# A change to a kernel

A Trainium2 kernel in raw Bass. Each change is traced through the code before it is run; then its result is given, and at the end why.

## The inputs

From the reference program:

~~~python
D_MODEL = 1024
BATCH = 1
SEQ = 256
DEPTH = 1
N_MEM = 256
MIX_WIDTH = D_MODEL
ML_HEADS = 4
ML_WIDTH = MIX_WIDTH // 2
ML_HEAD_DIM = ML_WIDTH // ML_HEADS
ML_CHUNK = 64
ML_CONV = 4
SWA_HEAD_DIM = 64
SWA_WIDTH = MIX_WIDTH - ML_WIDTH
SWA_HEADS = SWA_WIDTH // SWA_HEAD_DIM
SWA_KV_HEADS = SWA_HEADS // 4
SWA_GROUP = SWA_HEADS // SWA_KV_HEADS
SWA_KV_WIDTH = SWA_KV_HEADS * SWA_HEAD_DIM
WINDOW = 128
BLOCK = 128
REL_BUCKETS = 32
REL_MAX_DIST = 128
XA_HEADS = 4
XA_HEAD_DIM = D_MODEL // XA_HEADS
D_FF = 256 * ((8 * D_MODEL // 3 + 255) // 256)
FFN_CONV = 3
ALPHA = (2.0 * DEPTH) ** 0.25
BETA = (8.0 * DEPTH) ** -0.25
EPS = 1e-5
IN_SPLITS = (2 * ML_WIDTH, 3 * ML_WIDTH, 4 * ML_WIDTH, 4 * ML_WIDTH + ML_HEADS, 4 * ML_WIDTH + 2 * ML_HEADS, 4 * ML_WIDTH + 2 * ML_HEADS + SWA_WIDTH, 4 * ML_WIDTH + 2 * ML_HEADS + SWA_WIDTH + SWA_KV_WIDTH)
N_IN = IN_SPLITS[-1] + SWA_KV_WIDTH
f32 = jnp.float32
SC_WIDTH = D_MODEL // 4
SC_GROUPS = 4
SC_KERNEL = 3
def setup_inputs(seed=0):
    out = dict(first_inputs(seed))
    for name, value in second_inputs(seed + 1).items():
        if name != "x":
            out[name + "_2"] = value
    return out
def setup_inputs(seed=0):
    import zlib
    import numpy as np
    out = dict(_drawn_inputs(seed))
    spreads = {}
    factors = {'ml_conv_b': 8.0,
     'ml_i_bias': 42.468,
     'ml_norm_g': 4.99,
     'swa_sinks': 8.0,
     'ffn_conv_b': 5.156,
     'ssm_conv_b_2': 8.0,
     'ssm_d_2': 4.127,
     'ssm_norm_w_2': 5.217}
    for name, (base, spread) in spreads.items():
        noise = np.random.default_rng([zlib.crc32(name.encode()), seed]).standard_normal(out[name].shape)
        drawn = base * np.exp(spread * noise) if base else spread * noise
        out[name] = __import__('jax').numpy.asarray(drawn.astype(out[name].dtype))
    for name, factor in factors.items():
        out[name] = (out[name] * factor).astype(out[name].dtype)
    return out
~~~

## The kernel

This version passes the check below. Parts that the changes do not touch are left out, as marked.

~~~python
from contextlib import ExitStack
import numpy as np
import concourse.bass as bass
from concourse import mybir
F32 = mybir.dt.float32
F32R = mybir.dt.float32r
ALU = mybir.AluOpType
ACT = mybir.ActivationFunctionType
AX = mybir.AxisListType.X
T = 256
ALPHA = 2.0 ** 0.25
LN_EPS = 1e-5
# ... lines 13 to 19 left out
def _vec_layout():
    at = 0
    for name, n in (("ml_conv_w", 32), ("ml_conv_b", 8), ("ml_norm_g", 4), ("ln1_g", 8), ("ln1_b", 8),
                    ("ln2_g", 8), ("ln2_b", 8), ("ln3_g", 8), ("ln3_b", 8), ("ffn_conv_w", 132),
# ... lines 24 to 26 left out
                    ("w_dt", 64), ("ib", 1), ("fb", 1), ("dtb", 1), ("alog", 1), ("rel", 128)):
# ... lines 28 to 31 left out
CON = {"ident": 0, "mneg": 128, "mstrict": 256, "tri": 384, "ones": 512, "o128": 640, "o256": 768,
       "o1024": 896}
NC_ = 897
class Queue:
    def __init__(self, sem):
        self.sem, self.n, self.todo, self.seen = sem, 0, [], {}
    def wait(self, *tokens):
        need = {}
        for t in tokens:
            if t is not None:
                k = id(t[0])
                if t[1] > self.seen.get(k, 0) and t[1] > need.get(k, (None, 0))[1]:
                    need[k] = t
        for k, (sem, v) in need.items():
            self.seen[k] = v
            self.todo.append(lambda e, s=sem, v=v: e.wait_ge(s, v))
    def do(self, fn, *tokens, inc=True):
        self.wait(*tokens)
        if not inc:
            self.todo.append(fn)
            return None
        self.n += 1
        self.todo.append(lambda e: fn(e).then_inc(self.sem, 1))
        return (self.sem, self.n)
    def now(self):
        return (self.sem, self.n)
class Bank:
    def __init__(self, ap):
        self.ap, self.free, self.held = ap, [], False
class Banks:
    def __init__(self, banks):
        self.banks, self.i = banks, 0
    def get(self):
        while True:
            b = self.banks[self.i % len(self.banks)]
            self.i += 1
            if not b.held:
                return b
def build(nc, A, out):
    with ExitStack() as ctx:
# ... lines 72 to 75 left out
        PE, AC, DV, SP, GP = (Queue(sem(n)) for n in ("s_pe", "s_act", "s_dve", "s_sp", "s_pool"))
        con = sb("con", NC_)
# ... lines 78 to 81 left out
        X = sb("X", 2048)[:, :].rearrange("p (k t) -> p k t", t=T)
# ... lines 83 to 87 left out
        HIL = sb("HIL", 22 * T, F32R)[:, :].rearrange("p (k t) -> p k t", t=T)
# ... lines 89 to 92 left out
        SMALL = sb("small", 448)
        CB = sb("cb", 1024)
        bk = [Bank(ctx.enter_context(nc.psum_tensor(f"ps{i}", [128, 512], F32))[:, :]) for i in range(8)]
        lin, att = Banks(bk[0:3]), Banks(bk[3:8])
# ... lines 97 to 105 left out
        def C(name, n=128, p=128):
            return con[0:p, CON[name]:CON[name] + n]
        def V(name, i=0, n=1, p=128):
            return vec[0:p, VEC[name] + i:VEC[name] + i + n]
        def act(o, i, f, *w, **kw):
            return AC.do(lambda e: e.activation(o, i, f, **kw), *w)
        def tt(o, a, b, op, *w):
            return DV.do(lambda e: e.tensor_tensor(o, a, b, op), *w)
        def ts(o, a, s1, s2, op0, op1, *w):
            if op1 is None:
                return DV.do(lambda e: e.tensor_scalar(o, a, s1, None, op0), *w)
            return DV.do(lambda e: e.tensor_scalar(o, a, s1, s2, op0, op1), *w)
        def stt(o, a, s, b, op0, op1, *w):
            return DV.do(lambda e: e.scalar_tensor_tensor(out=o, in0=a, scalar=s, in1=b, op0=op0, op1=op1), *w)
        def copy(o, i, *w):
            return DV.do(lambda e: e.tensor_copy(o, i), *w)
        def recip(o, i, *w):
            return DV.do(lambda e: e.reciprocal(o, i), *w)
        def rstd(o, v, eps, *w):
            t = ts(o, v, eps, None, ALU.add, None, *w)
            return t, recip(o, o, act(o, o, ACT.Sqrt, t))
        def mm(o, l, r, *w, start=True, stop=True, inc=False):
            return PE.do(lambda e: e.matmul(o, l, r, start=start, stop=stop, skip_group_check=True), *w, inc=inc)
        def tr(o, i, ident, *w, inc=False):
            return PE.do(lambda e: e.transpose(o, i, ident), *w, inc=inc)
        nsem = [0]
        def dma(o, i, *w, s=None, q=None):
# ... lines 133 to 137 left out
            q.todo.append(lambda e: e.dma_start(o, i).then_inc(s, 16))
            return (s, 16)
        xT = A["xT"].rearrange("(k p) t -> p k t", p=128)
# ... lines 141 to 144 left out
        def add_mod(n):
            for _ in range(n):
                if mods:
                    g = mods.pop(0)
                    plan.append((("mod", g), A["mod_wT"][g * 128:(g + 1) * 128, :], 0, None))
# ... lines 150 to 152 left out
        def add(key, w, c0, kt, mod=0, spread=False):
            for k0 in range(0, kt, HALF):
                n = min(HALF, kt - k0)
                plan.append(((key, k0), plain(w, c0, k0, n), n, True))
                if spread and mod:
                    add_mod(1)
                    mod -= 1
            add_mod(mod)
        def add2(key, w, c0, key1, w1, c1, kt=8, mod=0):
            for k0 in range(0, kt, HALF):
                plan.append(((key, k0), plain(w, c0, k0, HALF), HALF, True))
                plan.append(((key1, k0), plain(w1, c1, k0, HALF), HALF, True))
            add_mod(mod)
        def add_wide(key, w, c0, kt, mod=0):
            for k0 in range(0, kt, 2):
                part = (slice(0, 128), slice(0, 2), slice(0, 512),
                        w[k0 * 128:(k0 + 2) * 128, c0:c0 + 512].rearrange("(k p) c -> p k c", p=128))
                plan.append(((key, k0), [part], 2, "wide"))
            add_mod(mod)
        w_in, w_out, w2 = A["w_in"], A["w_out"], A["w_in_2"]
        for c in range(4):
            add(("qk", c), w_in, 256 * c, 8, mod=min(c, 1))
        add_wide(("v", 0), w_in, 1024, 8, mod=2)
        add(("o", 0), w_in, 1536, 8, mod=0)
        add(("skv", 0), w_in, 2568, 8, mod=0)
        for c in range(2):
            for k0 in (0, 4):
                parts = [(slice(0, 128), slice(0, 4), slice(128 * g, 128 * g + 128),
                          w_in[k0 * 128:(k0 + 4) * 128, 2056 + 256 * g + 128 * c:2056 + 256 * g + 128 * c + 128]
                          .rearrange("(k p) c -> p k c", p=128)) for g in range(2)]
                plan.append(((("sq", c), k0), parts, 4, "pairs"))
        add(("o", 1), w_in, 1792, 8, mod=0)
        for k0 in (0, 4):
# ... lines 186 to 194 stand in the diff
                      w_out[512 + 256 * g:768 + 256 * g, 256 * c:256 * c + 256]
                      .rearrange("(j p) c -> p j c", p=64)) for g in range(2)]
            plan.append(((("wout", c), 4), parts, 4, True))
            add_mod(int(c < 3))
        add2(("xq", 0), A["xa_wq"], 0, ("xq", 1), A["xa_wq"], 256, mod=1)
        for c in (2, 3):
            add(("xq", c), A["xa_wq"], 256 * c, 8, mod=1)
        for c in range(4):
            add(("xo", c), A["xa_wo"], 256 * c, 8)
        for c in range(11):
            if c == 0:
                add2(("up", 0), A["ffn_w_up"], 0, ("up", 11), A["ffn_w_up"], 2816)
                continue
            add(("up", c), A["ffn_w_up"], 256 * c, 8)
            add(("up", 11 + c), A["ffn_w_up"], 2816 + 256 * c, 8)
        for c in range(4):
            add(("down", c), A["ffn_w_down"], 256 * c, 22, mod=2 - c % 2, spread=True)
        P2 = {"scb": 0, "scc": 256, "scx": 512, "q": 768, "k": 1024, "v": 1280, "z0": 1536, "z1": 1792,
              "xs0": 2048, "xs1": 2304, "bc": 2560}
# ... lines 214 to 225 stand in the diff
                add(("gl", 10 + c), w2, 2824 + 256 * (10 + c), 8)
        for c in range(4):
            add(("yc", c), A["w_ssm_out"], 256 * c, 4)
        add2(("wo", 0), A["w_o"], 0, ("wo", 1), A["w_o"], 256)
        for c in (2, 3):
            add(("wo", c), A["w_o"], 256 * c, 8)
        assert mods[0] >= 40, mods
        for c in range(11):
            if c == 0:
                add2(("fi", 0), A["w_ffn_in"], 0, ("fi", 11), A["w_ffn_in"], 2816)
                continue
            add(("fi", c), A["w_ffn_in"], 256 * c, 8, mod=1)
            add(("fi", 11 + c), A["w_ffn_in"], 2816 + 256 * c, 8)
        for c in range(4):
            add(("fo", c), A["w_ffn_out"], 256 * c, 22)
# ... lines 241 to 267 left out
        t_vec = dma(vec[:, :], A["vecs"])
        t_con = dma(con[:, :], A["consts"])
        t_cb = dma(CB[:, :], bass.AP(tensor=A["c"].tensor, offset=0, ap=[[0, 128], [1, 1024]]))
        MOD = SMALL[:, 168:424]
        GM = MOD[:, 72:104]
        def mod_step(g, w, t):
            col = MOD[:, g:g + 1]
            return DV.do(lambda e: e.scalar_tensor_tensor(out=w, in0=w, scalar=1.0, in1=CB[:, :], op0=ALU.mult,
# ... lines 276 to 333 left out
        class Inp:
            def __init__(self, hi, lo):
                self.hi, self.lo, self.tok, self.free = hi, lo, {}, []
            def put(self, k, n, src, *w):
# ... lines 338 to 340 left out
                for j in range(k, k + n):
                    self.tok[j] = (a, b)
                return b
        def three(o, lh, ll, rh, rl, start, stop, low=None):
            mm(o, lh, rh, start=start, stop=False)
            a, b = (ll, rh), (lh, rl)
            mm(o, *a, start=False, stop=False)
            PE.wait(low)
            return PE.do(lambda e: e.matmul(o, *b, start=False, stop=stop, skip_group_check=True), inc=stop)
# ... lines 350 to 357 left out
        def linears_g(keys, kt, x, outs=None):
            bs = [lin.get() for _ in keys]
# ... lines 360 to 366 left out
            for k0 in range(0, kt, HALF):
                n = min(HALF, kt - k0)
                ws = [weights(key, k0) for key in keys]
                for k in range(n):
                    kk = k0 + k
                    last = kk == kt - 1
                    for c, (h, hi, lo, ta, tb) in enumerate(ws):
                        PE.wait(ta, tb, x.tok[kk][0])
                        if oo[c][0][1] == "t":
                            PE.wait(x.tok[kk][1])
                        for o, kind, *rest in oo[c]:
                            if kind == "f":
                                cv = rest[0]
                                done[c] = three(o, cv(hi, k), cv(lo, k), x.hi[:, kk, :], x.lo[:, kk, :], first[c], last,
                                                x.tok[kk][1])
# ... lines 382 to 386 left out
                        if k == n - 1:
                            if not last:
                                fn = PE.todo.pop()
                                hfree[h] = [PE.do(fn)]
# ... lines 391 to 395 left out
        def wide_g(key, kt, x):
            bs = [lin.get() for _ in range(2)]
            done = [None] * 2
            for k0 in range(0, kt, 2):
                h, hi, lo, ta, tb = weights(key, k0)
                for k in range(2):
                    kk = k0 + k
                    PE.wait(ta, tb, *x.tok[kk])
# ... lines 404 to 408 left out
                hfree[h] = [PE.do(PE.todo.pop()) if done[1] is None else done[1]]
# ... lines 410 to 412 left out
        class Late(Inp):
# ... lines 414 to 416 left out
            def put_scaled(self, k, src, g, *w):
                a = act(self.hi[:, k, 0:T], src, ACT.Copy, *w, *self.free, scale=g)
                self.tok[k] = (a, stt(self.lo[:, k, 0:T], src, g, self.hi[:, k, 0:T].bitcast(F32), ALU.mult, ALU.subtract,
# ... lines 420 to 425 left out
        def late_g(keys, x):
            bs = []
            for c in range(len(keys)):
                bs.append([])
                for p in (lin, att):
                    bs[c].append(p.get())
                    bs[c][-1].held = True
            done = [None] * len(keys)
            PE.wait(*x.ext)
            for k0 in (0, HALF):
                ws = [weights(key, k0) for key in keys]
                for k in range(HALF):
                    kk = k0 + k
                    for c, (h, hi, lo, ta, tb) in enumerate(ws):
                        PE.wait(ta, tb, x.tok[kk][0])
                        for j, b in enumerate(bs[c]):
# ... lines 442 to 444 left out
                            done[c] = three(b.ap[:, 0:T + x.n], hi[:, k, cs], lo[:, k, cs], x.hi[:, kk, 0:T + x.n],
                                            x.lo[:, kk, 0:T + x.n], kk == 0, kk == 7, x.tok[kk][1])
                        if k == HALF - 1:
                            hfree[h] = [done[c] if kk == 7 else PE.do(PE.todo.pop())]
# ... lines 449 to 451 left out
        def steps_of(g, n):
            for _ in range(n):
                next(g)
# ... lines 455 to 466 left out
        def split(name, *w):
            src, hi, lo = vec[:, VEC[name]:VEC[name] + 64], HIH[:, 20, 0:64], HIL[:, 20, 0:64]
            a = act(hi, src, ACT.Copy, t_vec, *w)
            b = tt(lo, src, hi.bitcast(F32), ALU.subtract, a, *w)
            return (*(v.rearrange("p (k c) -> p k c", c=8) for v in (hi, lo)), (a, b))
# ... lines 472 to 495 left out
        UC = SMALL[:, 0:8].rearrange("p (m h) -> p m h", m=2)
# ... lines 497 to 515 left out
        wh, wl, tw = split("w_if")
        silu = None
        for c in range(4):
# ... lines 519 to 526 left out
            if c == 1:
                g = lin.get()
                PE.wait(*g.free, *tw)
# ... lines 530 to 604 left out
        b.free = [t_uc, t_em]
# ... lines 606 to 611 left out
        def mlstm(hp):
            AR, EM, DN = ml_arenas[hp]
# ... lines 614 to 625 left out
            tw = None
            for h in range(2):
                act(AR[:, h, 0:256], AR[:, h, 0:256], ACT.Exp, a3, t_uc, *fr, scale=-1.0, bias=UC[:, 0, h0 + h:h0 + h + 1])
                tw = act(AR[:, h, 256:384], AR[:, h, 256:384], ACT.Exp, scale=-1.0, bias=UC[:, 1, h0 + h:h0 + h + 1])
# ... lines 630 to 750 left out
        def swa_end(bo):
            for n in range(2):
                tq = copy(SQT[:, :, n * 128:(n + 1) * 128], bo[n].ap.rearrange("p (j q) -> p j q", j=4), got["att", 0], got["att", 1])
                bo[n].free, bo[n].held = [tq], False
# ... lines 755 to 766 left out
        fr = [PE.now(), DV.now(), AC.now()]
        bo = [att.get(), att.get()]
        for b in bo:
            b.held = True
# ... lines 771 to 774 left out
        def resid(c, b, t, alpha=ALPHA):
            xc = X[:, 2 * c:2 * c + 2, :]
            t = stt(xc, xc, alpha, wide2(b.ap), ALU.mult, ALU.add, t, t_x)
# ... lines 778 to 783 left out
        DG = st[:, 2:4, :].rearrange("p a (m n) -> p a m n", m=2)
        SN = SMALL[:, 424:436]
        o1024 = con[:, CON["o1024"]:CON["o1024"] + 1]
        def preload(fn):
            act(SN[0:1, 11:12], con[0:1, CON["ones"]:CON["ones"] + 1], fn, t_con)
        def part(a, q, i, *w):
            b, n = stb["b"].ap, stb["n"]
            for which, v in ((0, a), (1, q)):
# ... lines 792 to 794 left out
                for m in range(2):
                    col = (2 * which + m) * n + i
                    t = mm(b[:, col:col + 1], v[:, m * 128:(m + 1) * 128], o1024, inc=m == 1)
            return t
        def open_stats(n):
            stb["b"], stb["n"] = att.get(), n
# ... lines 801 to 829 left out
        def diag(v, i):
            return tt(DG[:, i, :, :], C("ident").unsqueeze(1).to_broadcast([128, 2, 128]),
                      v.unsqueeze(2).to_broadcast([128, 2, 128]), ALU.mult, DV.now(), t_con, *dgf[i])
        def spread(v, i):
            t = diag(v, i)
            b = att.get()
            t = mm(b.ap[:, 0:T], C("ones"), DG[:, i, :, :].rearrange("p m n -> p (m n)"), t, *b.free, inc=True)
            dgf[i] = [t]
            return b, t
        dgf = [[], []]
        def finish(mean, eps, t):
# ... lines 841 to 846 left out
            a = DV.do(lambda e: e.tensor_reduce(SN[:, lo:4], b.ap[:, lo * n:4 * n].rearrange("p (c i) -> p c i", i=n), AX,
                                                ALU.add), t)
            b.free = [a]
            if mean:
                a = tt(SN[:, 8:10], SN[:, 0:2], SN[:, 0:2], ALU.mult, a)
                a = stt(SN[:, 2:4], SN[:, 2:4], eps, SN[:, 8:10], ALU.add, ALU.subtract, a)
                a = ts(SN[:, 2:4], SN[:, 2:4], eps, None, ALU.max, None, a)
            else:
                a = ts(SN[:, 2:4], SN[:, 2:4], eps, None, ALU.add, None, a)
# ... lines 856 to 866 left out
        def apply(bm, br, src, dst, gcol, bcol, inp, *w, dfree=None, square=None, ready=None):
            br, tr_ = br
            pend, held, fin = None, [], {}
            def tail(u, a, h):
                k, n = u
                d = dst(k, n)
                for i in range(n):
                    if inp is not None:
                        x = ts(d[:, i, :], d[:, i, :], gcol(k + i), bcol(k + i), ALU.mult, ALU.add, a, t_vec, h)
                    else:
                        x = act(d[:, i, :], d[:, i, :], ACT.Identity, a, t_vec, scale=gcol(k + i), bias=bcol(k + i))
# ... lines 878 to 881 left out
                for i in range(n):
                    inp.tok[k + i] = (h, x)
# ... lines 884 to 886 left out
            for k, n in UNITS:
                d = dst(k, n)
# ... lines 889 to 897 left out
                if inp is not None:
                    for i in range(n):
                        h = act(inp.hi[:, k + i, :], d[:, i, :], ACT.Identity, t, t_vec, *inp.free,
                                scale=gcol(k + i), bias=bcol(k + i))
                else:
                    h = square(k, n, d, t)
                if inp is None:
                    held.append(((k, n), t, h))
# ... lines 906 to 912 left out
            for p in held[:3]:
                tail(*p)
            sqp["rest"] = [lambda p=p: tail(*p) for p in held[3:]]
            return fin
        def layer_norm(gn, bn, inp, t, square=None):
            bm, br = finish(True, LN_EPS, t)
            xs = lambda k, n: X[:, k:k + n, :]
            return apply(bm, br, xs, xs, lambda k: V(gn, k), lambda k: V(bn, k), inp, square=square)
# ... lines 921 to 925 left out
        x1.free = [PE.now()]
# ... lines 927 to 931 left out
        SX = SMALL[:, 40:168]
        ph = [PE.now(), DV.now(), AC.now()]
        tqc = []
        two = linears([("xq", 0), ("xq", 1)], 8, x1)
        for c in range(4):
            b, t = two[c] if c < 2 else linear(("xq", c), 8, x1)
            tqc.append(copy(QC[:, 2 * c:2 * c + 2, :], wide2(b.ap), t, *ph))
            b.free = [tqc[-1]]
        oc = Inp(INH, INL)
        oc.free = [PE.now()]
        OCF = fat(8)
        def xattn():
# ... lines 944 to 947 left out
            for i in range(6):
                if i < 4:
                    h = i
                    b = att.get()
                    PE.wait(*b.free, tqc[h], *t_kc)
                    for n in range(2):
                        for d in range(2):
                            t = mm(b.ap[:, n * T:(n + 1) * T], QC[:, 2 * h + d, n * 128:(n + 1) * 128], KC[:, 2 * h + d, :],
                                   start=d == 0, stop=d == 1, inc=(n == 1 and d == 1))
                    mxx, nmx, rsx = (SX[:, 32 * h + 2 * k:32 * h + 2 * k + 2] for k in range(3))
                    t = DV.do(lambda e, b=b, mxx=mxx: e.tensor_reduce(mxx, wide2(b.ap), AX, ALU.max), t, *ph)
                    t = ts(nmx, mxx, -0.0625, None, ALU.mult, None, t)
                    for n in range(2):
                        te = act(PX[:, h % 2, n, :], b.ap[:, n * T:(n + 1) * T], ACT.Exp, t, *pf[h % 2], *ph, scale=0.0625,
                                 bias=nmx[:, n:n + 1], accum_out=rsx[:, n:n + 1])
                    b.free = [te]
                    t = recip(rsx, rsx, te)
                    for n in range(2):
                        t2_ = ts(PX[:, h % 2, n, :], PX[:, h % 2, n, :], rsx[:, n:n + 1], None, ALU.mult, None, t)
                    lg[h] = t2_
                if 1 <= i < 5:
                    h = i - 1
                    b = att.get()
                    PE.wait(*b.free, lg[h])
                    for m in range(2):
                        for n in range(2):
                            t = tr(b.ap[:, m * T + n * 128:m * T + n * 128 + 128], PX[:, h % 2, n, m * 128:m * 128 + 128],
                                   C("ident"), inc=(m == 1 and n == 1))
# ... lines 976 to 978 left out
                if i >= 2:
                    h = i - 2
                    b = att.get()
                    PE.wait(*b.free, pr[h])
                    for d in range(2):
                        for m in range(2):
                            t = mm(b.ap[:, d * T:(d + 1) * T], VC[:, m, h * 256 + d * 128:h * 256 + d * 128 + 128],
                                   PY[:, h % 2, m, :], start=m == 0, stop=m == 1, inc=(d == 1 and m == 1))
                    yf[h % 2] = [t]
                    t = copy(OCF[:, 2 * h:2 * h + 2, :], wide2(b.ap), t, *ph)
                    b.free = [t]
                    oc.put(2 * h, 2, OCF[:, 2 * h:2 * h + 2, :], t)
                yield
        for _ in xattn():
            pass
        for c in range(4):
            b, t = linear(("xo", c), 8, oc)
            t = resid(c, b, t)
            t = stats(c, X[:, 2 * c:2 * c + 2, :], t, True)
# ... lines 998 to 1003 stand in the diff
        GB = [fat(2) for _ in range(NG)]
        gfree = [[PE.now(), DV.now(), AC.now()] for _ in range(NG)]
        hid = Inp(HIH, HIL)
        hid.free = [PE.now()]
        two = linears([("up", 0), ("up", 11)], 8, x2)
        late = None
        def hid_mul(c, tgl, tc):
            return c, tt(GA[c % NG], GA[c % NG], GB[c % NG], ALU.mult, tgl, *tc)
        def hid_put(c, t):
            gfree[c % NG] = [hid.put(2 * c, 2, GA[c % NG], t)]
        for c in range(11):
            s = c % NG
            b, t = linear(("up", c), 8, x2) if c else two[0]
# ... lines 1017 to 1022 left out
            tc2 = conv2(GB[s], b.ap, 3, "ffn_conv_w", "ffn_conv_b", 44, 22 + 2 * c, t, *gfree[s])
            b.free = tc2
            late = (c, act(GA[s], GA[s], ACT.Gelu_apprx_tanh, *tc), tc2)
        hid_put(*hid_mul(*late))
        def fold():
            if sqp["fold"]:
                p, h = sqp["fold"]
                if p == 0:
                    open_stats(4)
                v = SQ[:, p % 2, 0:T]
                t = tt(v, v, SQ[:, p % 2, T:2 * T], ALU.add, h)
                sqp["t"] = part(None, v, p, None, t)
                sqf[p % 2] = [sqp["t"]]
                sqp["fold"] = None
# ... lines 1037 to 1060 stand in the diff
        xg.vector(1, BG.unsqueeze(2), t_gg)
        xg.vector(2, MOD[:, 0:8].unsqueeze(2).to_broadcast([128, 8, 2]), t_gg)
        at[0] = base + 12
        A1, A2 = fa(1), fa(1)
        QGA, QGT = fat(2), fat(2)
        HB = fat(8)
        ph = [PE.now(), DV.now(), AC.now()]
        sb3 = att.get()
        sb3.held = True
# ... lines 1070 to 1078 stand in the diff
            t = resid(c, b, t)
            xc = X[:, 2 * c:2 * c + 2, :]
            sq = SQ[:, int(c > 0), :].rearrange("p (b t) -> p b t", t=T)
            qg = QGT if c else QGA
            q = act(sq, xc, ACT.Square, t, *sqf[int(c > 0)])
            for i in range(2):
                g = act(qg[:, i, :], xc[:, i, :], ACT.Square, t, t_g, *ph, scale=V("ln3_g", 2 * c + i))
            if c < 3:
                for i in range(2):
                    k = 2 * c + i
                    for dst, co in ((A1, G2), (A2, GBN)):
                        if k:
                            t_a = stt(dst, X[:, k, :], co[:, k:k + 1], dst, ALU.mult, ALU.add, t, DV.now())
                        else:
                            t_a = ts(dst, X[:, k, :], co[:, k:k + 1], None, ALU.mult, None, t, t_cs, *ph)
# ... lines 1094 to 1106 left out
            for k in (2 * c, 2 * c + 1):
                xg.put_scaled(k, X[:, k, :], GG[:, k:k + 1], t, t_gg)
        def sums():
            PE.wait(*sb3.free, t_q, t_m, t_s, t_a, t_con)
            for m in range(2):
                col(m, 0, 1, st[:, 0, :], o1024, m == 0, False)
                col(m, 1, 1, A1, ones1, False, False)
                col(m, 2, 1, A2, ones1, False, False)
# ... lines 1115 to 1117 left out
            for m in range(2):
                for i in range(2):
                    col(m, 0, 3, X[:, 6 + i, :], MV[:, i, :], False, False)
# ... lines 1121 to 1127 left out
        def rows3(t):
            y = CH[:, 0:10].rearrange("p (m j) -> p m j", j=5)
            m_, q_, b_, e_, p_ = (y[:, :, j] for j in range(5))
            mm2, r, r2, s0 = (CH[:, 10 + 2 * i:12 + 2 * i] for i in range(4))
            a = copy(y, Y3, t)
            sb3.free, sb3.held = [a], False
            a = tt(mm2, m_, m_, ALU.mult, a)
            a = stt(e_, e_, LN_EPS, mm2, ALU.add, ALU.subtract, a)
            a = ts(e_, e_, LN_EPS, None, ALU.max, None, a)
# ... lines 1137 to 1139 left out
            c = stt(p_, q_, -2.0, p_, ALU.mult, ALU.add, c)
            c = stt(p_, mm2, CST[:, 0:1], p_, ALU.mult, ALU.add, c)
            d = stt(b_, m_, CST[:, 1:2], b_, ALU.mult, ALU.subtract)
# ... lines 1143 to 1145 left out
            c = stt(p_, b_, -2.0, p_, ALU.mult, ALU.add, c, d)
            c = tt(p_, p_, r, ALU.mult, c)
            c = ts(p_, p_, CST[:, 2:3], RMS_EPS, ALU.add, ALU.add, c)
            a = ts(p_, p_, RMS_EPS, None, ALU.max, None, c)
            a = act(s0, p_, ACT.Sqrt, a)
            recip(r2, s0, a)
            return tm, tr_, r2
        MB, RB = st[:, 0, :], st[:, 1, :]
        def rows_out(ts_):
            b = att.get()
            PE.wait(*b.free)
            for i in range(2):
                t = mm(b.ap[:, i * T:(i + 1) * T], C("ones"), DG[:, i, :, :].rearrange("p m n -> p (m n)"), ts_[i], inc=i == 1)
            dgf[0] = dgf[1] = [t]
            t = act(st[:, 0:2, :], wide2(b.ap), ACT.Copy, t)
            b.free = [t]
# ... lines 1162 to 1167 stand in the diff
        tm, tr_, r2 = rows3(t_sum)
# ... lines 1169 to 1188 stand in the diff
            vs = [FR[:, 66 + 6 * i + 3 * j:69 + 6 * i + 3 * j] for j in range(2)]
            for j, b in enumerate(bs):
                a = copy(vs[j], b.ap[:, T:T + 3], t)
                a = stt(dst[:, j, :], MB, vs[j][:, 0:1], b.ap[:, 0:T], ALU.mult, ALU.subtract, a, t_rows, *ph)
                b.free, b.held = [a], False
            return vs, tt(dst, dst, over(RB, 2), ALU.mult, a)
        def settle(vs, a, dst):
            for j in range(2):
                a = stt(dst[:, j, :], dst[:, j, :], vs[j][:, 1:2], R2, ALU.subtract, ALU.mult, a, t_r2)
                t = act(dst[:, j, :], dst[:, j, :], ACT.Identity, a, scale=-1.0, bias=vs[j][:, 2:3])
            return t
        def h1_put(c):
            k = 2 * c
            d = HB[:, k:k + 2, :]
            a = tt(d, X[:, k:k + 2, :], over(R2, 2), ALU.mult, t_d[c], t_r2)
            for i in range(2):
# ... lines 1205 to 1211 stand in the diff
            t = tt(h1.lo[:, k:k + 2, :], HB[:, k:k + 2, :], h1.hi[:, k:k + 2, :].bitcast(F32), ALU.subtract, h, x, *h1.free)
            for i in range(2):
                h1.tok[k + i] = (h, t)
        at[0] = base2 = 0
        Z = fat(4)
        Q2, K2 = fat(2), fat(2)
        V2 = fa(2).rearrange("p (m c) -> p m c", m=2)
        XS = fat(4)
        BCT = fat(2)
        XD = fa(4).rearrange("p (m c) -> p m c", m=2)
        sc_at = at[0]
        SCB, SCC = fat(2), fat(2)
        def ev(name, dst, func=None, got=None):
            b, t = got or linear((name, 2), 8, h1)
            if func is not None:
                t = act(dst, wide2(b.ap), func, t)
            else:
                t = copy(dst, wide2(b.ap), t)
# ... lines 1230 to 1254 stand in the diff
            tdt = three(bdt.ap[0:8, 0:T], wh[:, k, :], wl[:, k, :], h1.hi[:, k, :], h1.lo[:, k, :], k == 0, k == 7)
        b, t = linear(("v", 2), 8, h1, lambda p: [
# ... lines 1257 to 1262 stand in the diff
        dt, aa, ee, uu, ac, nac, one = (v[0:8, :] for v in ROWS)
        def dt_chain():
            t = ts(dt, bdt.ap[0:8, 0:T], V("dtb", p=8), None, ALU.add, None, tdt)
            bdt.free = [t]
            t = act(aa, dt, ACT.Abs, t)
            t = act(ee, aa, ACT.Exp, t, scale=-1.0)
            ta = ts(uu, ee, 1.0, None, ALU.add, None, t)
            yield
            tl = act(aa, uu, ACT.Ln, ta)
            tb = stt(ee, uu, -1.0, ee, ALU.add, ALU.subtract, ta)
            tb2 = recip(uu, uu, tb, tl)
            tb3 = tt(ee, ee, uu, ALU.mult, tb2)
            t = tt(aa, aa, ee, ALU.subtract, tb3, tl)
            t = stt(dt, dt, 0.0, aa, ALU.max, ALU.add, t)
# ... lines 1277 to 1279 left out
            tA = act(an, V("alog", p=8), ACT.Exp, tb3, t_dt)
            t = ts(aa, dt, an, -1.0, ALU.mult, ALU.mult, tA, t_dt)
            to = DV.do(lambda e: e.memset(one, 1.0))
            t_ac = DV.do(lambda e: e.tensor_tensor_scan(ac, one, aa, 0.0, ALU.mult, ALU.add), t, to)
            t_nac = ts(nac, ac, -1.0, None, ALU.mult, None, t_ac)
            yield
            b = att.get()
            PE.wait(*b.free, t_nac, t_dt)
            for x, src in enumerate((dt, nac)):
                for m in range(2):
                    t = tr(b.ap[:, 16 * x + 8 * m:16 * x + 8 * m + 8], src[:, m * 128:(m + 1) * 128], con[0:8, 0:8], inc=(x == 1 and m == 1))
            t_dc = copy(MOD[:, 128:160], b.ap[:, 0:32], t)
# ... lines 1292 to 1298 left out
        for i, (n, dst) in enumerate((("xs0", XS[:, 0:2, :]), ("xs1", XS[:, 2:4, :]), ("bc", BCT))):
            b, t = linear((n, 2), 8, h1)
            tc = conv2(dst, b.ap, 4, "ssm_conv_w", "ssm_conv_b", 6, 2 * i, t)
            b.free = tc
            if silu:
                t_xs.append(silu())
            silu = lambda dst=dst, tc=tc: act(dst, dst, ACT.Silu, *tc)
# ... lines 1306 to 1310 left out
        t_xs.append(silu())
# ... lines 1312 to 1314 left out
        for i in range(2):
            tcc[i] = ts(SCB[:, i, :], SCC[:, i, :], V("sc_conv_w", 2 * 2 + i), None, ALU.mult, None, t)
        for s_ in (1, 2):
            for i in range(2):
                tcc[i] = stt(SCB[:, i, s_:T], SCC[:, i, 0:T - s_], V("sc_conv_w", (2 - s_) * 2 + i), SCB[:, i, s_:T],
                             ALU.mult, ALU.add, tcc[i])
        b, t2_ = linear(("scb", 2), 8, h1)
        t = tt(SCB, SCB, wide2(b.ap), ALU.mult, *tcc, t2_)
        b.free = [t]
# ... lines 1324 to 1326 left out
        for i in range(2):
            t_z.append(ev(f"z{i}", Z[:, 2 * i:2 * i + 2, :], func=ACT.Silu))
        GLS = fat(16)
        t_gl = {}
        t_br = {}
        def gates():
            def gate(c):
                b, t = yield from linear_g(("gl", c), 8, h1)
                dst = GLS[:, 2 * c:2 * c + 2, :] if c < 8 else GLC[:, 2 * c - 16:2 * c - 14, :]
                t_gl[c] = act(dst, wide2(b.ap), ACT.Sigmoid, t, *ph)
                b.free = [t_gl[c]]
                yield
            def branch(key, c, x, g):
                b, t = yield from linear_g((key, c), 2, x)
                dst = GLS[:, 2 * g:2 * g + 2, :]
                t_br[g] = tt(dst, dst, wide2(b.ap), ALU.mult, t, t_gl[g])
# ... lines 1343 to 1359 left out
        GLC = fat(8)
        def sbreak():
            fr = []
            ms = C("mstrict").unsqueeze(1).to_broadcast([128, 2, 128])
            for hp in range(2):
                b0 = [att.get(), att.get()]
                for h in range(2):
                    P = slice(64 * h, 64 * h + 64)
                    PE.wait(*b0[h].free, t_q2, t_k2)
                    mm(b0[h].ap[:, 0:256], K2[P, hp, 0:128], Q2[P, hp, :])
                    t = mm(b0[h].ap[:, 256:384], K2[P, hp, 128:256], Q2[P, hp, 128:256], inc=True)
                    tz = ts(ZT[:, h, :], b0[h].ap[:, 0:384], 0.125, None, ALU.mult, None, t, *fr)
                    b0[h].free = [tz]
                ta = act(LK, ZT, ACT.Abs, tz, *fr)
                t = act(LK, LK, ACT.Exp, ta, scale=-1.0)
                yield 1
                t = act(LK, LK, ACT.Ln, t, bias=1.0)
                t = stt(LK, ZT, 0.0, LK, ALU.max, ALU.add, t)
                tlm = ts(LM[:, :, 128:256], LK[:, :, 128:256], -1.0, None, ALU.mult, None, t, *fr)
                tlm = stt(LM[:, :, 0:128], LK[:, :, 0:128], -1.0, ms, ALU.mult, ALU.mult)
                tlm = stt(LM[:, :, 256:384], LK[:, :, 256:384], -1.0, ms, ALU.mult, ALU.mult)
                tz = tt(ZT, ZT, LK, ALU.subtract, t)
                yield 1
                br, bs = att.get(), att.get()
                r3 = wide2(br.ap)
                PE.wait(*br.free, tlm)
                mm(r3, C("tri"), LM[:, :, 0:256], start=True, stop=False)
                t = mm(r3[:, :, 128:256], C("ones"), LM[:, :, 256:384], start=False, stop=True, inc=True)
                s3 = bs.ap[:, 0:256].rearrange("p (h n) -> p h n", h=2)
                t2_ = mm(s3, C("tri"), LM[:, :, 256:384], *bs.free, inc=True)
# ... lines 1390 to 1397 left out
                bo = att.get()
                PE.wait(*bo.free, t, t_v2)
                for h in range(2):
                    P = slice(64 * h, 64 * h + 64)
                    cs = slice(hp * 128 + 64 * h, hp * 128 + 64 * h + 64)
                    mm(bo.ap[P, 0:256], V2[:, 0, cs], ZT[:, h, 0:256], start=True, stop=False)
                    t = mm(bo.ap[P, 128:256], V2[:, 1, cs], ZT[:, h, 256:384], start=False, stop=True, inc=h == 1)
                t = copy(Q2[:, hp, :], bo.ap[:, 0:256], t)
                bo.free = [t]
                yb.put(hp, 1, Q2[:, hp:hp + 1, :], t)
# ... lines 1408 to 1411 left out
        mn = C("mneg").unsqueeze(1).to_broadcast([128, 2, 128])
        def ssm_values():
            for m in range(2):
                b = att.get()
                PE.wait(*b.free, *t_xs)
                for k in range(4):
                    t = tr(b.ap[:, k * 128:(k + 1) * 128], XS[:, k, m * 128:(m + 1) * 128], C("ident"), inc=k == 3)
                t_xd = tt(XD[:, m, :].rearrange("p (h d) -> p h d", h=8), b.ap.rearrange("p (h d) -> p h d", h=8),
                          MOD[:, 128 + 8 * m:136 + 8 * m].unsqueeze(2).to_broadcast([128, 8, 64]), ALU.mult, t, t_dc)
# ... lines 1421 to 1423 left out
        def ssm_scores(gi, *w):
            P = slice(64 * gi, 64 * gi + 64)
            b = att.get()
            PE.wait(*b.free)
            mm(b.ap[:, 0:256], BCT[P, 0, 0:128], BCT[P, 1, :])
            t = mm(b.ap[:, 256:384], BCT[P, 0, 128:256], BCT[P, 1, 128:256], inc=True)
            got["cb", gi] = copy(CBS, b.ap[:, 0:384], t, *w)
            b.free = [got["cb", gi]]
        def ssm_pair(gi, hp, AR, n, *w):
            h0 = 4 * gi + 2 * hp
            b = att.get()
            PE.wait(*b.free, t_ac)
            for h in range(2):
                t = mm(b.ap[:, h * T:(h + 1) * T], con[0:8, h0 + h:h0 + h + 1].to_broadcast([8, 128]), ac, inc=h == 1)
# ... lines 1438 to 1440 left out
            t = copy(AR[:, :, 128:256], m3[:, :, 128:256])
            b.free = [t]
            for h in range(2):
                act(AR[:, h, 0:256], AR[:, h, 0:256], ACT.Exp, t, t_dc, bias=MOD[:, 144 + h0 + h:145 + h0 + h])
                te = act(AR[:, h, 256:384], AR[:, h, 256:384], ACT.Exp, bias=MOD[:, 152 + h0 + h:153 + h0 + h])
            t = tt(AR, AR, CBS.unsqueeze(1).to_broadcast([128, 2, 384]), ALU.mult, te, got["cb", gi])
            yield n
            bo = att.get()
            PE.wait(*bo.free, t, got["xd"])
            for h in range(2):
                P2_ = slice(64 * h, 64 * h + 64)
                cs = slice((h0 + h) * 64, (h0 + h) * 64 + 64)
                mm(bo.ap[P2_, 0:256], XD[:, 0, cs], AR[:, h, 0:256], start=True, stop=False)
                to_ = mm(bo.ap[P2_, 128:256], XD[:, 1, cs], AR[:, h, 256:384], start=False, stop=True, inc=h == 1)
            kb = h0 // 2
            t = stt(XS[:, kb, :], XS[:, kb, :], V("ssm_d", kb), bo.ap[:, 0:256], ALU.mult, ALU.add, to_)
# ... lines 1457 to 1460 left out
        def ssm_norm(gi):
# ... lines 1462 to 1464 left out
            b = att.get()
            PE.wait(*b.free, tq)
            for k in range(2):
                t = mm(b.ap[:, 0:256], C("o256"), Z[:, 2 * gi + k, :], start=k == 0, stop=k == 1, inc=k == 1)
            t0, t = rstd(Z[:, 2 * gi, :], b.ap[:, 0:256], RMS_EPS, t)
            b.free = [t0]
            for k in range(2):
                t2_ = stt(XS[:, 2 * gi + k, :], XS[:, 2 * gi + k, :], V("ssm_norm_w", 2 * gi + k), Z[:, 2 * gi, :],
# ... lines 1473 to 1484 left out
        rotate([ssm_pair(1, 0, AR0, 2, got["pair", 0, 1][1]), ssm_pair(1, 1, ZT, 1, PE.now(), DV.now(), AC.now())], fill)
# ... lines 1486 to 1501 left out
        MO = fat(8)
        mof = [PE.now(), DV.now(), AC.now()]
        def post(key, kt, inp, gi, waits, last):
            two = linears([(key, 0), (key, 1)], kt, inp) if kt == 8 else []
            for c in range(4):
                b, t = two[c] if c < len(two) else linear((key, c), kt, inp)
                ts_ = stats(c, wide2(b.ap), t, False)
                for i in range(2):
                    k = 2 * c + i
                    tm_ = act(MO[:, k, :], b.ap[:, i * T:(i + 1) * T], ACT.Copy, t, t_gm, *waits, scale=GM[:, gi + k:gi + k + 1])
# ... lines 1512 to 1541 left out
        h2.free = [PE.now()]
        HB = MO[:, 0:4, :]
# ... lines 1544 to 1551 left out
        hd.free = [PE.now()]
# ... lines 1553 to 1656 left out
~~~

## The check

Each version is built for the chip and then run in the instruction-level simulator with its race detector on. The run must end, and the outputs must be finite and agree with the reference within bounds. A version can fail by a data race, a semaphore race, a deadlock, NaN or inf, wrong values, a read of memory that it has not written, or a refusal by the build. The simulator fills memory that was never written with NaN and refuses most reads of bytes that still belong to an earlier tile. The race detector takes semaphore waits and drains, with what follows from them, as order. Queue order serves between TensorE's matmuls and transposes, except in the row-tile case below; on another engine it does not order a compute instruction's write after an earlier compute instruction's read, whatever the distance. It also counts as data races, when nothing orders them, two engines on one PSUM bank and 32-partition quadrant, reads included; two matmuls from different row tiles of one tiling mode into one bank and quadrant; and two Pool instructions in which different Q7 cores both read or both write the same 16 partitions, the cores being counted from each operand's start partition. A wait on an engine's compute instruction covers its earlier compute instructions. Most reads of SBUF or PSUM bytes last written under another tensor's name are refused, padding included.

## Change 1, to the kernel above

~~~diff
--- before.py
+++ after.py
@@ -186,9 +186,9 @@
             plan.append(((("mem", 0), k0), [(slice(0, 128), slice(0, 4), slice(0, 256),
                          A["memT"][k0 * 128:(k0 + 4) * 128, :].rearrange("(k p) t -> p k t", p=128))], 4, False))
         for c in range(4):
-            add(("kv", c), A["xa_wkv"], 256 * c, 8, mod=2)
+            add(("kv", c), A["xa_wkv"], 256 * c, 8, mod=1)
         for c in range(2):
-            add_wide(("kv", 4 + c), A["xa_wkv"], 1024 + 512 * c, 8, mod=3)
+            add_wide(("kv", 4 + c), A["xa_wkv"], 1024 + 512 * c, 8, mod=2)
         for c in range(4):
             plan.append(((("wout", c), 0), plain(w_out, 256 * c, 0, 4), 4, True))
             parts = [(slice(64 * g, 64 * g + 64), slice(0, 4), slice(0, 256),
@@ -214,12 +214,12 @@
         assert mods[0] >= 16, mods
         add2(("q", 2), w2, P2["q"], ("k", 2), w2, P2["k"])
         for n in ("scc", "scx", "v", "xs0", "xs1", "bc", "scb", "z0", "z1"):
-            add((n, 2), w2, P2[n], 8, mod=int(n in ("xs0", "xs1", "scb", "z0", "z1")))
+            add((n, 2), w2, P2[n], 8, mod=int(n in ("v", "xs0", "xs1", "bc", "scb", "z0", "z1")))
         for c in range(4):
-            add(("gl", c), w2, 2824 + 256 * c, 8)
+            add(("gl", c), w2, 2824 + 256 * c, 8, mod=int(c > 1))
             add(("ya", c), A["w_sc_out"], 256 * c, 2)
         for c in range(4, 10):
-            add(("gl", c), w2, 2824 + 256 * c, 8, mod=int(c > 5))
+            add(("gl", c), w2, 2824 + 256 * c, 8, mod=1)
         for c in range(4):
             add(("yb", c), A["w_sb_out"], 256 * c, 2)
             if c < 2:
@@ -998,6 +998,24 @@
         x2 = Inp(INH, INL)
         x2.free = [PE.now()]
         layer_norm("ln2_g", "ln2_b", x2, t)
+        FR = SMALL[:, 328:424]
+        GG, BG, G2, GBN, CST = FR[:, 0:8], FR[:, 8:16], FR[:, 16:24], FR[:, 24:32], FR[:, 32:35]
+        MV = FR[:, 36:42].rearrange("p (k j) -> p k j", j=3)
+        CH = FR[:, 42:66]
+        ones1 = con[:, CON["ones"]:CON["ones"] + 1]
+        g3, b3 = V("ln3_g", n=8), V("ln3_b", n=8)
+        stt(G2, g3, 1.0 / 1024, g3, ALU.mult, ALU.mult)
+        stt(GBN, g3, 1.0 / 1024, b3, ALU.mult, ALU.mult)
+        DV.do(lambda e: e.memset(MV, 1.0 / 1024))
+        copy(MV[:, :, 1], G2[:, 6:8], DV.now())
+        copy(MV[:, :, 2], GBN[:, 6:8])
+        stt(CH[:, 0:8], b3, 1.0 / 1024, b3, ALU.mult, ALU.mult)
+        DV.do(lambda e: e.tensor_reduce(CST[:, 0:1], G2, AX, ALU.add), DV.now())
+        DV.do(lambda e: e.tensor_reduce(CST[:, 1:2], GBN, AX, ALU.add))
+        t_cs = DV.do(lambda e: e.tensor_reduce(CST[:, 2:3], CH[:, 0:8], AX, ALU.add))
+        b = att.get()
+        t_cs = copy(CST, b.ap[:, 0:3], mm(b.ap[:, 0:3], C("ones"), CST, t_cs, *b.free, inc=True))
+        b.free = [t_cs]
         at[0] = base
         NG = 3
         GA = [fat(2) for _ in range(NG)]
@@ -1037,24 +1055,9 @@
         sqp = {"fold": None}
         def mod_bias(a, b):
             return tt(MOD[:, a:b], MOD[:, a:b], V("mod_b", a, b - a), ALU.add, DV.now())
-        FR = SMALL[:, 328:424]
-        GG, BG, G2, GBN, CST = FR[:, 0:8], FR[:, 8:16], FR[:, 16:24], FR[:, 24:32], FR[:, 32:35]
-        MV = FR[:, 36:42].rearrange("p (k j) -> p k j", j=3)
-        CH = FR[:, 42:66]
-        ones1 = con[:, CON["ones"]:CON["ones"] + 1]
-        g3, b3 = V("ln3_g", n=8), V("ln3_b", n=8)
         t_gm = stt(GM[:, 0:8], MOD[:, 8:16], 1.0, V("g_pre_mix", n=8), ALU.add, ALU.mult, mod_bias(0, 16))
         tt(GG, g3, GM[:, 0:8], ALU.mult, t_gm)
         t_gg = tt(BG, b3, GM[:, 0:8], ALU.mult)
-        stt(G2, g3, 1.0 / 1024, g3, ALU.mult, ALU.mult)
-        stt(GBN, g3, 1.0 / 1024, b3, ALU.mult, ALU.mult)
-        DV.do(lambda e: e.memset(MV, 1.0 / 1024))
-        copy(MV[:, :, 1], G2[:, 6:8], DV.now())
-        copy(MV[:, :, 2], GBN[:, 6:8])
-        stt(CH[:, 0:8], b3, 1.0 / 1024, b3, ALU.mult, ALU.mult)
-        DV.do(lambda e: e.tensor_reduce(CST[:, 0:1], G2, AX, ALU.add), DV.now())
-        DV.do(lambda e: e.tensor_reduce(CST[:, 1:2], GBN, AX, ALU.add))
-        t_cs = DV.do(lambda e: e.tensor_reduce(CST[:, 2:3], CH[:, 0:8], AX, ALU.add))
         xg = Late(INHX, INLX, 4)
         xg.free = [PE.now()]
         xg.vector(0, GG.unsqueeze(2), t_gg)
@@ -1070,9 +1073,6 @@
         Y3 = sb3.ap[:, 0:10].rearrange("p (m j) -> p m j", j=5)
         def col(m, j, n, lhs, rhs, first, last):
             return mm(Y3[:, m, j:j + n], lhs[:, m * 128:(m + 1) * 128], rhs, start=first, stop=last, inc=last)
-        b = att.get()
-        t_cs = copy(CST, b.ap[:, 0:3], mm(b.ap[:, 0:3], C("ones"), CST, t_cs, *b.free, inc=True))
-        b.free = [t_cs]
         t_q = t_m = t_a = t_g = None
         for c in range(4):
             b, t = linear(("down", c), 22, hid)
@@ -1162,6 +1162,7 @@
             return t
         h1 = Inp(HIH[:, 8:16, :], HIL[:, 8:16, :])
         h1.free = [PE.now()]
+        wh, wl, tw = split("w_dt", PE.now())
         g = late_g([("q", 2), ("k", 2)], xg)
         steps_of(g, 2)
         t_sum = sums()
@@ -1169,20 +1170,19 @@
         steps_of(g, 3)
         t_rows = rows_out((tm, tr_))
         t_r2 = diag(r2, 0)
+        steps_of(g, 1)
+        b2 = att.get()
+        b2.held = True
+        t_r2 = mm(b2.ap[:, 0:T], C("ones"), DG[:, 0, :, :].rearrange("p m n -> p (m n)"), t_r2, *b2.free, inc=True)
+        dgf[0] = [t_r2]
+        R2 = b2.ap[:, 0:T]
         t_d = []
-        for c in range(4):
+        def x3_put(c):
             xc, d = X[:, 2 * c:2 * c + 2, :], HB[:, 2 * c:2 * c + 2, :]
             t = tt(d, xc, over(MB, 2), ALU.subtract, t_rows, *ph)
             t = tt(d, d, over(RB, 2), ALU.mult, t)
             t_d.append([act(X[:, k, :], HB[:, k, :], ACT.Identity, t, t_vec, scale=V("ln3_g", k), bias=V("ln3_b", k))
                         for k in (2 * c, 2 * c + 1)][1])
-            if c == 0:
-                steps_of(g, 1)
-                b2 = att.get()
-                b2.held = True
-                t_r2 = mm(b2.ap[:, 0:T], C("ones"), DG[:, 0, :, :].rearrange("p m n -> p (m n)"), t_r2, *b2.free, inc=True)
-                dgf[0] = [t_r2]
-                R2 = b2.ap[:, 0:T]
         units = run(g)
         def centre(i, unit, dst):
             bs, t = unit
@@ -1205,7 +1205,10 @@
                 h = act(h1.hi[:, k + i, :], HB[:, k + i, :], ACT.Identity, a, t_gm, *h1.free,
                         scale=GM[:, k + i:k + i + 1], bias=MOD[:, k + i:k + i + 1])
             for i in range(2):
-                x = act(HB[:, k + i, :], HB[:, k + i, :], ACT.Identity, a, scale=GM[:, k + i:k + i + 1], bias=MOD[:, k + i:k + i + 1])
+                if c < 2:
+                    x = act(HB[:, k + i, :], HB[:, k + i, :], ACT.Identity, a, scale=GM[:, k + i:k + i + 1], bias=MOD[:, k + i:k + i + 1])
+                else:
+                    x = ts(HB[:, k + i, :], HB[:, k + i, :], GM[:, k + i:k + i + 1], MOD[:, k + i:k + i + 1], ALU.mult, ALU.add, h)
             return h, x
         def h1_low(c, h, x):
             k = 2 * c
@@ -1230,25 +1233,27 @@
             b.free = [t]
             return t
         SCX = SCB
+        x3_put(0)
+        x3_put(1)
+        p0 = h1_put(0)
+        x3_put(2)
         late = late_g([("scc", 2)], xg)
         steps_of(late, 2)
-        cq = [centre(i, units[i], dst) for i, dst in enumerate((Q2, K2))]
-        p0 = h1_put(0)
+        h1_low(0, *p0)
         p1 = h1_put(1)
-        h1_low(0, *p0)
+        x3_put(3)
+        cq = [centre(0, units[0], Q2)]
+        h1_low(1, *p1)
         p2 = h1_put(2)
-        h1_low(1, *p1)
+        cq.append(centre(1, units[1], K2))
         units = run(late)
         late = late_g([("scx", 2)], xg)
         steps_of(late, 2)
+        h1_low(2, *p2)
+        p3 = h1_put(3)
+        h1_low(3, *p3)
         cs_ = centre(2, units[0], SCC)
-        p3 = h1_put(3)
-        h1_low(2, *p2)
-        h1_low(3, *p3)
-        t_q2 = settle(*cq[0], Q2)
-        t_k2 = settle(*cq[1], K2)
         units = run(late)
-        wh, wl, tw = split("w_dt", PE.now())
         bdt = lin.get()
         PE.wait(*bdt.free, *tw)
         for k in range(8):
@@ -1257,6 +1262,8 @@
             (p[:, 256 * m:256 * m + 256], "t", m, lambda w, k: w[:, k, :]) for m in range(2)])
         t_v2 = copy(V2, wide2(b.ap), t)
         b.free = [t_v2]
+        t_q2 = settle(*cq[0], Q2)
+        t_k2 = settle(*cq[1], K2)
         t_scc = settle(*cs_, SCC)
         t_scx = settle(*centre(3, units[0], SCX), SCX)
         b2.held, b2.free = False, [DV.now()]
~~~

### Trace

1. Diff in order:
 - Plan: `kv` mods go 2→1 and 3→2. `v` and `bc` gain one each, `gl` 2 and 3 gain one each, and `gl` 4 and 5 gain one each.
 - FR constants (`G2`, `GBN`, `MV`, `CH`, `CST`) and the `CST` matmul move from before `down` to after `ln2`. This touches SMALL 328:424 and one att bank.
 - `split("w_dt")` moves ahead of `late_g` for q/k (HIH/HIL row 20).
 - The `b2` matmul moves ahead of the x3 loop, which becomes `x3_put(c)`.
 - `h1_put` for c≥2 does the in-place affine on DVE.
 - x3, h1, centre and settle calls are reordered.

2. Mod counts. Old: qk 3, v 2, kv 8+6, wout 3, xq 1+2, which makes 25; `down` adds 2+1+2+1, giving 31. Then 5 and 4 (`gl` 6..9) make 40. New: 3+2+4+4+3+3=19, then 25 after `down`, then 7+2+6=15, again 40. If `mods` counts up from 0 (its initialiser is left out), `mods[0] >= 16` meets 25 and `mods[0] >= 40` meets exactly 40, as before.

3. Are columns 0..15 ready when `mod_bias(0, 16)` runs, before `down`? New running count: qk 3, v 5, kv 9, wide kv 13, wout 16. The sixteenth (g=15) follows `wout` 2, long before `up`. `mod_bias` waits `DV.now()`, and `mod_step` runs on DVE. The later biases are left out, but the total reaches 40 after `gl` 9 in both versions.

4. The FR block, early. `MOD = SMALL[:, 168:424]`, so FR is MOD 160:256. GM is MOD 72:104, SX is SMALL 40:168, SN is 424:436, and the dt columns are MOD 128:160: no printed overlap. Does anything printed between the new and old places write FR? The `up` loop writes GA, GB and hid, none of which is FR. GG and BG are still written at the old place, in FR 0:16, disjoint from `G2` at 16:24 onwards.

5. Waits inside the block. `copy(MV[:, :, 1], G2[:, 6:8], DV.now())` waits for the memset and both stt, so the next copy is ordered as well. The first reduce waits `DV.now()`, covering `CH[:, 0:8]`; the other two follow that wait. The matmul waits `t_cs`, and the copy into `CST` waits the matmul: the read of `CST` on PE precedes its overwrite. `vec` was waited on by DVE (`t_vec` in `tail`). Constants have been used by PE matmuls in `spread`, behind `t_con`.

6. Bank for that matmul. `att.get()` now follows `layer_norm`. The statistics bank and the two `spread` banks are the last ones taken; a fourth of five comes next, and `*b.free` guards it. `b.free = [t_cs]` is set after the copy. The `up` loop takes lin banks through `linear`, so after `sb3` the att index is where it was; `sb3` and the CST bank have merely swapped.

7. Later readers of the constants. `t_cs` is waited by `ts(dst, ... t, t_cs, *ph)`, so A1 and A2 come after it. PE reads `MV` in `sums` after waiting `t_a`, which follows. `rows3` overwrites `CH[:, 0:10]` after `t_sum`, later than the reduce that read CH.

8. `split("w_dt", PE.now())` early: does row 20 still hold `hid` data in use? `hid` fills rows 0..21, and its last reader is the `down` c=3 group, whose final matmul increments. `PE.now()` is at or past it, and it covers earlier matmuls. Both ACT's `hi` and DVE's `lo` receive that token. Until the dt matmuls, the printed writer of HIH/HIL is h1, rows 8..15. `xg` is written while `down` still reads `hid`, so its arrays are not these rows. The names `wh, wl, tw` are not rebound at build level in between, and PE waits `*tw`.

9. Late steps and `b2`. Steps on `g` remain 2+3+1, then `run`. Held banks: q/k take two lin and two att, `b2` one att, `scc` one lin and one att: 3 of 3 lin, 4 of 5 att. No other get occurs there, so the loop in `get` ends. Before the `scx` get, `centre(0)` and `centre(1)` have released q and k. `scc` is still held at that get, and is freed by `centre(2)` before `bdt` and `v`, as in the old order; lin rotation is unchanged.

10. Can the new order wait in a circle? Each token names an instruction already placed in its queue, so every printed wait points backwards in build order. `scx` matmuls waiting for the centre of q depend on DVE work whose PE inputs are earlier.

11. `x3_put`/`h1_put` by hand. Calls: x3(0), x3(1), h1(0), x3(2), low(0), h1(1), x3(3), low(1), h1(2), low(2), h1(3), low(3). `t_d` has entries 0 and 1 when `h1_put(0)` reads index 0, entry 2 before `h1_put(2)`, and entry 3 before `h1_put(3)`. Each `h1_put` waits `t_d[c]`, the second ACT write of X, which covers the first, before overwriting HB. ACT's write of X waits the DVE reader, which waits `t_rows`, later on ACT than the `put_scaled` reads and after PE's `sums`. HB pairs for different c are disjoint.

12. The DVE affine for c=2,3: `ts(HB..., GM..., MOD..., ALU.mult, ALU.add, h)`. `h` is the second `hi` activation, so both ACT reads of HB have ended. `h` waited `a` and `t_gm`, which orders DVE's own writes of HB, GM and MOD. Operands are SBUF with `[128,1]` scalars on the same partitions, legal. The Trainium skill (VectorE page) says a same-engine read after write needs a wait; `h1_low` waits `h, x`, and `x` is the DVE token. Two roundings against one fused multiply-add differ by ulps, and `lo` still subtracts `hi` from the stored value.

13. Do Q2 and K2 stay intact until the delayed `settle`? In the old order h1 writes of HB 0..2 already fell between centre and settle, and HB 6:8 came before settle too, so HB and Q2/K2 must be disjoint for right values. V2 is its own allocation after K2. `vs` are FR 66..89, distinct per i and j. R2 remains in held `b2`, read by DVE only; `b2` is released after all settles with `DV.now()`. `t_q2` and `t_k2` are first used in `sbreak`, later. SCC is centred no earlier relative to h1 than before.

14. No fault followed from the printed lines. The riskiest new access is the early write of row 20, closed by `split("w_dt", PE.now())`; next is the DVE in-place write, closed by `h`. What remains is an unseen user of SMALL 328:424 or a hidden mod use. The forecast is a pass.

Verdict before the run: it passes the check (chance of passing: 86 in 100).

### Result

The version failed with a data race.

~~~text
RaceCondition: Single-core race (core 0)
READ(HIL) without proper synchronization with prior op WRITE(HIL) which is DVE instruction #612, but this READ is only synchronized with DVE instructions through #606.
Prior Instruction I-10710 : DVE TensorTensor out=[dt.float32r@HIL_set+3072:[[5632, 128], [1, 512]]] in=[dt.float32@FA_set+9728:[[15360, 128], [1, 512]], dt.float32@HIH_set+3072:[[5632, 128], [1, 512]]] op=AluOpType.subtract  update:S[s_dve]++1
Current Instruction I-4670 :  PE Matmult out=[dt.float32@ps2_set:[[512, 8], [1, 256]]] in=[dt.float32r@HIL_set+3072:[[5632, 128], [1, 256]], dt.float32r@HIH_set+5152:[[5632, 128], [1, 8]]] start_tensor_calc=False stop_tensor_calc=False tile_size=(128, 32) tile_position=(0, 0) 
~~~

## Trying a fix

The prior line is `h1_low(2)`: DVE #612 writes 512 elements of HIL from 3072 = 12*256, so `h1.lo` rows 4 and 5. The current line is the `(lh, rl)` matmul of `three` in the dt loop at k = 4: it reads that row with `wh` at 5152 = 20*256 + 4*8. PE is ordered only through DVE #606. The loop names no `h1.tok` and passes no `low`; its only input wait is `*tw`. Formerly `split("w_dt", PE.now())` followed `h1_low(3, *p3)`, so `tw` covered every h1 write on ACT and DVE. Moving the split ahead of `late_g` removed that cover for all eight k. PE needs both writes of each row done. Waiting for them in the loop keeps the early split; `linear` already waits for its own inputs.

~~~diff
--- before.py
+++ after.py
@@ -1258,4 +1258,5 @@
         PE.wait(*bdt.free, *tw)
         for k in range(8):
+            PE.wait(*h1.tok[k])
             tdt = three(bdt.ap[0:8, 0:T], wh[:, k, :], wl[:, k, :], h1.hi[:, k, :], h1.lo[:, k, :], k == 0, k == 7)
         b, t = linear(("v", 2), 8, h1, lambda p: [
~~~

`h1.tok[k]` holds the ACT token of the high part and the DVE token of the low part, both set by `h1_low` for all eight k before the loop. PE therefore waits for both writes. All the tokens lie earlier in build order and depend on no dt matmul, so no circle arises; banks and space are unchanged. The remaining risk is a later hidden reader that leaned on the old `tw`, or a moved settle; a pass is likely. Chance of passing: 89 in 100.

The patched version passed the check.

The run confirms that the wait on `h1.tok[k]` closes the race and that no second fault stood behind it in the check; the patched version was not run on a chip. It cures the fault and keeps the whole change. It orders slightly more than needed: the first two matmuls of `three` read only `h1.hi`, yet also wait for the low token, which `low` could carry. The printed lines show no other place to mend.

## Why change 1 failed

The rule is that a wait on a compute instruction's token orders what that token covers, which is the instruction named and the earlier compute instructions on that engine's queue, together with what those had themselves waited for. It orders nothing later on that queue. The check states what a wait covers and counts what follows from it. Before the change the dt loop had no wait of its own for h1. It was protected by accident, because the ACT and DVE instructions of `split` stood behind all h1 writes on both queues, and `*tw` carried that order to PE.

Once the split stands before `late_g([("q", 2), ("k", 2)], xg)`, its tokens are older than every h1 write. They still guard `wh` and `wl`, but no write of h1. Other waits of PE reached DVE #606, and `h1_low(2)`, as #612, lies past that.

The Trainium skill (architecture page) says that the engines run in parallel and synchronise only through semaphores. A chip could therefore read the old contents of an h1 row that no other wait covers, such as row 4 of `h1.lo` in the report, and give a wrong dt.

The trace in hindsight. Step 8 went wrong. It tested the moved `split` for the bytes of row 20 and closed with "PE waits `*tw`", taking that token to guard only `wh` and `wl`. It never listed which other writes the old, later token covered. Step 9 came to `bdt` only for banks, and step 11 traced the writers of h1 without its first reader. The printed call passes `h1.hi[:, k, :], h1.lo[:, k, :]` straight to `three`, while the `linear` code has `PE.wait(ta, tb, x.tok[kk][0])`. Comparing the old and new places of `split` with `h1_low(3, *p3)` would have settled it. Step 14's "No fault followed from the printed lines" is false. So is its sentence that what remains is an unseen user of SMALL or a hidden mod use, because the reader left without order is the printed dt loop. The mod totals of step 2, 25 after `down` and 40 after `gl` 9, stand.

To carry over. When an instruction whose token another engine waits on is moved earlier, list every access that the old token covered and the new one does not, and check that each conflicting access after that wait is still ordered after it, by its own token or by another wait.
